# A change to a kernel

A Trainium2 kernel in raw Bass. Each change is traced through the code before it is run; then its result is given, and at the end why.

## The inputs

From the reference program:

~~~python
D_MODEL = 1024
BATCH = 1
SEQ = 1024
DEPTH = 1
ATTN_PATTERNS = ((128, 1), (512, 4), (2048, 16))
N_GROUPS_A = 3
HEADS_PER_GROUP = 4
N_HEADS_A = N_GROUPS_A * HEADS_PER_GROUP
HEAD_DIM_A = 128
D_ATTN = N_HEADS_A * HEAD_DIM_A
D_ATTN_OUT = HEADS_PER_GROUP * HEAD_DIM_A
BLOCK_A = 128
N_HEADS_B = 8
HEAD_DIM_K = 128
HEAD_DIM_V = 128
D_KEY_B = N_HEADS_B * HEAD_DIM_K
D_VAL_B = N_HEADS_B * HEAD_DIM_V
CONV_WIDTH = 4
CHUNK = 64
N_BRANCHES = 2
D_FF = ((8 * D_MODEL // 3 + 255) // 256) * 256
EPS = 1e-6
IN_SPLITS = (D_ATTN, D_ATTN, D_ATTN, D_KEY_B, D_KEY_B, D_VAL_B, D_VAL_B, N_HEADS_B, N_HEADS_B, N_BRANCHES * D_MODEL)
D_IN = 3 * D_ATTN + 2 * D_KEY_B + 2 * D_VAL_B + 2 * N_HEADS_B + N_BRANCHES * D_MODEL
kernel_name = 'hybrid_dilated_swa_gated_deltanet'
_drawn_inputs = setup_inputs
def setup_inputs(seed: int = 0) -> dict:
    key = jax.random.key(seed)
    ks = jax.random.split(key, 16)
    f32 = jnp.float32
    def nrm(k, shape, fan_in):
        return jax.random.normal(k, shape, f32) * (fan_in ** -0.5)
    def gain(k, shape):
        return 1.0 + 0.02 * jax.random.normal(k, shape, f32)
    x = jax.random.normal(ks[0], (BATCH, SEQ, D_MODEL), f32)
    a_log = jnp.log(jax.random.uniform(ks[4], (DEPTH, N_HEADS_B), f32, minval=1.0, maxval=16.0))
    dt = jnp.exp(jax.random.uniform(ks[5], (DEPTH, N_HEADS_B), f32, minval=math.log(1e-3), maxval=math.log(1e-1)))
    dt_bias = dt + jnp.log(-jnp.expm1(-dt))
    return {
        'x': x,
        'norm_mix': gain(ks[1], (DEPTH, D_MODEL)),
        'w_in': nrm(ks[2], (DEPTH, D_MODEL, D_IN), D_MODEL),
        'conv_w': nrm(ks[3], (DEPTH, CONV_WIDTH, 2 * D_KEY_B + D_VAL_B), CONV_WIDTH),
        'a_log': a_log,
        'dt_bias': dt_bias,
        'dn_norm': gain(ks[6], (DEPTH, HEAD_DIM_V)),
        'w_proj_attn': nrm(ks[7], (DEPTH, D_ATTN_OUT, D_MODEL), D_ATTN_OUT),
        'w_proj_delta': nrm(ks[8], (DEPTH, D_VAL_B, D_MODEL), D_VAL_B),
        'w_out': nrm(ks[9], (DEPTH, D_MODEL, D_MODEL), D_MODEL),
        'norm_ffn': gain(ks[10], (DEPTH, D_MODEL)),
        'w_gate': nrm(ks[11], (DEPTH, D_MODEL, D_FF), D_MODEL),
        'w_up': nrm(ks[12], (DEPTH, D_MODEL, D_FF), D_MODEL),
        'w_down': nrm(ks[13], (DEPTH, D_FF, D_MODEL), D_FF),
        'norm_final': gain(ks[14], (D_MODEL,)),
    }
def setup_inputs(seed=0):
    import zlib
    import numpy as np
    out = dict(_drawn_inputs(seed))
    spreads = {}
    factors = {'norm_mix': 4.163, 'dn_norm': 8.0, 'norm_ffn': 13.329, 'norm_final': 8.234}
    for name, (base, spread) in spreads.items():
        noise = np.random.default_rng([zlib.crc32(name.encode()), seed]).standard_normal(out[name].shape)
        drawn = base * np.exp(spread * noise) if base else spread * noise
        out[name] = jnp.asarray(drawn.astype(out[name].dtype))
    for name, factor in factors.items():
        out[name] = (out[name] * factor).astype(out[name].dtype)
    return out
~~~

## The kernel

This version passes the check below. Parts that the changes do not touch are left out, as marked.

~~~python
import math
from contextlib import ExitStack
import numpy as np
import concourse.bass as bass
from concourse import mybir
F32 = mybir.dt.float32
F32R = mybir.dt.float32r
I32 = mybir.dt.int32
U8 = mybir.dt.uint8
ALU = mybir.AluOpType
ACT = mybir.ActivationFunctionType
AXX = mybir.AxisListType.X
ds = bass.ds
P = 128
S = 1024
D = 1024
KT = D // P
HALF = 512
NSLOT = 4
DILATION = (1, 4, 16)
NHA = 12
# ... lines 22 to 28 stand in the diff
COL_QA, COL_KA, COL_VA = 0, D_ATTN, 2 * D_ATTN
COL_QD = 3 * D_ATTN
# ... lines 31 to 34 left out
PASSES = ((0, 0), (0, 1), (1, 0))
def wait(eng, sem, value):
    if isinstance(value, int) and value <= 0:
        return
    eng.wait_ge(sem, value)
def build(nc, x, norm_mix, w_in, conv_w, a_log, dt_bias, dn_norm, w_proj_attn, w_proj_delta,
          w_out, norm_ffn, w_gate, w_up, w_down, norm_final, out):
    ctx = ExitStack()
    with ctx:
        place = [nc.sbuf_base + (-nc.sbuf_base) % 64]
        def at(name, shape, dt, offset):
            return nc.alloc_sbuf_tensor_at(name, shape, dt, offset=offset)
        passed = {}
        def wait_alone(eng, s_, value):
            if isinstance(value, int) and value <= 0:
                return
            eng.wait_ge(s_, value)
            if not isinstance(value, int):
                if eng not in passed:
                    passed[eng] = sem(f"passed{len(passed)}")
                eng.sem_inc(passed[eng], 1)
# ... lines 56 to 62 left out
        def sem(name):
            return ctx.enter_context(nc.semaphore(name))
# ... lines 65 to 73 left out
        norm_ffn_c = keep("norm_ffn_c", [P, KT])
        norm_final_c = keep("norm_final_c", [P, KT])
# ... lines 76 to 80 left out
        for slot in range(2):
            raw.append(keep(f"raw{slot}", [P, KT, P]))
            wpart.append([keep(f"w_hi{slot}", [P, KT, P], F32R), keep(f"w_lo{slot}", [P, KT, P], F32R)])
        slot2 = place[0]
        raw.append(keep("raw2", [P, KT, P]))
        wpart.append([keep("w_hi2", [P, KT, P], F32R), keep("w_lo2", [P, KT, P], F32R)])
# ... lines 87 to 93 stand in the diff
        h_t = at("h_t", [P, KT, S], F32, work + 65536)
        assert work + 98304 <= nc.sbuf_usable_end, (work, nc.sbuf_usable_end)
        bank = [ctx.enter_context(nc.psum_tensor(f"bank{i}", [P, HALF], F32)) for i in range(8)]
        D0, D1, X0, X1, Y0, Y1, Z0, Z1 = range(8)
        scr_stat = nc.dram_tensor("scr_stat", [3, 2 * S], F32).ap()
        scr_rows = nc.dram_tensor("scr_rows", [3, NHB, S], F32).ap()
        scr_branch = nc.dram_tensor("scr_branch", [(NSLOT + NHB) * P, S], F32).ap()
        scr_gate = nc.dram_tensor("scr_gate", [2 * D, S], F32).ap()
        raw_loaded = [sem(f"raw_loaded{i}") for i in range(3)]
        weights_split = sem("weights_split")
        projected = sem("projected")
        consts = sem("consts")
        const_step = sem("const_step")
        params = sem("params")
        conv_loaded = sem("conv_loaded")
        class Phase:
            def __init__(self, base, per, period, used):
                self.base, self.per, self.period, self.used = base, per, period, used
            def tile(self, it, i):
                return self.per * it + (self.base + i)
# ... lines 114 to 121 stand in the diff
            base += per * iters
            used += per * iters // period
        def load_weights(sp, phase, it, i, src):
            n = phase.tile(it, i)
            wait_alone(sp, weights_split, n + (FREE - phase.period + 1))
            slot = i % phase.period
            sp.dma_start(raw[slot][:, 0:src.shape[1], :], src).then_inc(raw_loaded[slot], 16)
        def split_weights(pool, phase, it, i, kt=KT):
            n, slot = phase.tile(it, i), i % phase.period
            hi, lo = wpart[slot]
            pool.wait_ge(raw_loaded[slot], phase.use(it, i) * 16)
            wait_alone(pool, projected, n * 2 + 2 * (FREE - phase.period + 1))
            nc.gpsimd.tensor_copy(hi[:, 0:kt, :], raw[slot][:, 0:kt, :])
            pool.drain()
            nc.gpsimd.tensor_tensor(lo[:, 0:kt, :], raw[slot][:, 0:kt, :], hi[:, 0:kt, :].bitcast(F32),
                                    ALU.subtract).then_inc(weights_split, 1)
        def dense_k(pe, phase, it, i, half, k, kt, dst, rhs, free=None, closed=True):
            n, slot = phase.tile(it, i), i % phase.period
            if k == 0:
                if half == 0:
                    pe.wait_ge(weights_split, n + (FREE + 1))
                if free is not None:
                    wait(pe, *free)
            for wp, ap in PASSES:
                last = nc.tensor.matmul(bank[dst][:, :], wpart[slot][wp][:, k, :],
                                        rhs[ap][:, k, half * HALF:(half + 1) * HALF],
                                        start=k == 0 and (wp, ap) == PASSES[0],
                                        stop=closed and k == kt - 1 and (wp, ap) == PASSES[-1])
            if k == kt - 1 and closed:
                last.then_inc(projected, 1)
        def done(phase, it, i, half):
            return phase.tile(it, i) * 2 + (2 * FREE + half + 1)
        def w_cols(w, col, kt=KT):
            return w.rearrange("(k p) n -> p k n", p=P)[:, 0:kt, ds(col, P)]
# ... lines 156 to 175 left out
        x_turned = sem("x_turned")
        x_weighted, x_high, x_low = sem("x_weighted"), sem("x_high"), sem("x_low")
# ... lines 178 to 180 left out
        x_load = [sem(f"x_load{i}") for i in range(KT)]
# ... lines 182 to 445 left out
        scored, scaled, maxed, exped = sem("scored"), sem("scaled"), sem("maxed"), sem("exped")
# ... lines 447 to 712 left out
        def segment(eng, s, g, dense, side, side_s, mix=None, extra=None):
# ... lines 714 to 747 left out
        OB = ((D0, D1), (Y0, Y1))
# ... lines 749 to 955 left out
        for n_ in range(8):
# ... lines 957 to 1289 left out
        def delta_iteration(eng, h, dense, own, side, mix=None):
            conv, silu, square, rows_, prepare = own
# ... lines 1292 to 1321 left out
        def load_rows(act, h):
# ... lines 1323 to 1325 left out
            for j in range(3):
                src = scr_rows[j][ds(h, 1), :] if not isinstance(h, int) else scr_rows[j][h:h + 1, :]
# ... lines 1328 to 1330 left out
        def store_delta(sp, h):
            sp.wait_ge(dl["out"], h + 1)
            sp.dma_start(scr_branch[ds(h * P + NSLOT * P, P), :], z_now[:, :]).then_inc(dl["stored"], 16)
        def delta_sp(sp):
            def step(h):
                for i, c in enumerate((COL_QD, COL_KD, COL_VD, COL_Z)):
                    load_weights(sp, ph["delta"], h, i, w_cols(w_in2, h * P + c))
                    if i == 1 and not isinstance(h, int):
                        store_delta(sp, h - 2)
            step(0)
            step(1)
# ... lines 1342 to 1351 stand in the diff
        def out_sp(sp):
            def x_columns(it, i):
                sp.dma_start(x_tile[i][:, :, :],
                             x[0].rearrange("(c p) n -> p c n", p=P)[:, :, ds((it * 2 + i) * P, P)]).then_inc(x_here[i], 16)
            for i in range(2):
                load_weights(sp, ph["out"], 0, i, w_cols(w_out[0], i * P))
# ... lines 1358 to 1363 stand in the diff
                    sp.wait_ge(projected, done(ph["out"], it - 1, i, 1))
                    x_columns(it, i)
        def out_pe(pe):
            def product(it, i, half, k, free):
                dense_k(pe, ph["out"], it, i, half, k, KT, OB[i][half], act_in, free, closed=False)
            def residual(it, i, half):
# ... lines 1370 to 1374 left out
                last.then_inc(projected, 1)
# ... lines 1376 to 1392 left out
        def out_act(act):
            def step(it):
                for i in range(2):
                    for half in range(2):
                        act.wait_ge(projected, done(ph["out"], it, i, half))
                        hs = slice(half * HALF, (half + 1) * HALF)
                        b = bank[OB[i][half]]
# ... lines 1400 to 1411 stand in the diff
                    for half in range(2):
                        hs = slice(half * HALF, (half + 1) * HALF)
                        dve.wait_ge(h_squared, it * 4 + (half + 2 * i + 1))
                        v.tensor_tensor(sq_sum[:, hs], sq_sum[:, hs], sq_now[:, hs], ALU.add).then_inc(h_summed, 1)
                        dve.drain()
        def norm_pe(pe, count):
# ... lines 1418 to 1421 left out
            last.then_inc(n_sum, 1)
        def norm_act(act, number):
            act.wait_ge(n_sum, number)
            for half in range(2):
                nc.scalar.activation(rms[:, half * HALF:(half + 1) * HALF], bank[X0 + half][:, :], ACT.Ln,
# ... lines 1427 to 1597 stand in the diff
                    pe.wait_ge((f_scaled_act, f_scaled)[half], c - len(FB) + 1)
                for f in range(4):
                    last = nc.tensor.transpose(bank[FB[c % len(FB)][half]][:, f * P:(f + 1) * P],
                                               h_t[:, 4 * half + f, c * P:(c + 1) * P], ident[:, :])
                last.then_inc(f_turned_half[half], 1)
            pe.wait_ge(f_weighted, 2 * KT - 1)
            for c in range(len(FB)):
                turn(c, 0)
            pe.wait_ge(f_summed, 2 * KT)
# ... lines 1607 to 1609 left out
            last.then_inc(f_ones, 1)
            pe.wait_ge(f_weighted, 2 * KT)
            for c in range(len(FB)):
                turn(c, 1)
            for c in range(len(FB), KT):
# ... lines 1615 to 1637 stand in the diff
            for c in range(KT):
                sp.wait_ge(f_scaled, c + 1)
# ... lines 1640 to 1646 stand in the diff
            setup_sp(sp)
            attention_sp(sp)
            delta_sp(sp)
# ... lines 1650 to 1656 stand in the diff
            pool.sem_inc(weights_split, FREE)
# ... lines 1658 to 1665 left out
            with pool.Fori(0, NHB) as h:
                for i in range(4):
                    split_weights(pool, ph["delta"], h, i)
            gates_pool(pool)
            merge_pool(pool)
# ... lines 1671 to 1677 stand in the diff
            attention(pe, dense_att_pe, att_pe, nothing, decay_pe)
            delta_iteration(pe, 0, dense_delta_pe, [nothing] * 5, att_pe, nothing)
            pe.wait_ge(st_copied, 3 * NSLOT)
            pe.wait_ge(scaled, NP_SLOT * NSLOT)
# ... lines 1682 to 1685 left out
            gates_pe(pe)
# ... lines 1687 to 1693 stand in the diff
            setup_act(act)
# ... lines 1695 to 1698 left out
            mix_act_engine(act, NSLOT - 1, "end")
            gates_act(act)
            merge_act(act)
# ... lines 1702 to 1708 stand in the diff
            setup_vec(dve)
            dve.wait_ge(consts, 3)
            attention(dve, nothing, att_vec, mix_vec_engine, decay_vec)
            dve.wait_ge(projected, done(ph["attn"], NSLOT - 1, 8, 1))
# ... lines 1713 to 1719 left out
            gates_vec(dve)
# ... lines 1721 to 1727 stand in the diff
def kernel(**inputs):
# ... lines 1729 to 1732 left out
    for name in INS:
        a = np.ascontiguousarray(inputs[name])
        arrays[f"in_{name}"] = a
        args.append(nc.dram_tensor(f"in_{name}", a.shape, mybir.dt.from_np(a.dtype), kind="ExternalInput").ap())
# ... lines 1737 to 1740 left out
~~~

## The check

Each version is built for the chip and then run in the instruction-level simulator with its race detector on. The run must end, and the outputs must be finite and agree with the reference within bounds. A version can fail by a data race, a semaphore race, a deadlock, NaN or inf, wrong values, a read of memory that it has not written, or a refusal by the build. The simulator fills memory that was never written with NaN and refuses most reads of bytes that still belong to an earlier tile. The race detector takes semaphore waits and drains, with what follows from them, as order. Queue order serves between TensorE's matmuls and transposes, except in the row-tile case below; on another engine it does not order a compute instruction's write after an earlier compute instruction's read, whatever the distance. It also counts as data races, when nothing orders them, two engines on one PSUM bank and 32-partition quadrant, reads included; two matmuls from different row tiles of one tiling mode into one bank and quadrant; and two Pool instructions in which different Q7 cores both read or both write the same 16 partitions, the cores being counted from each operand's start partition. A wait on an engine's compute instruction covers its earlier compute instructions. Most reads of SBUF or PSUM bytes last written under another tensor's name are refused, padding included.

## Change 1, to the kernel above

~~~diff
--- before.py
+++ after.py
@@ -22,7 +22,7 @@
 NHB = 8
 NCH = S // P
 DFF = ((8 * D // 3 + 255) // 256) * 256
-FF_CHUNKS = (8, 8, DFF // P - 16)
+NFF = DFF // P
 EPS = 1e-6
 NEG = -1e30
 D_ATTN = NHA * P
@@ -87,7 +87,6 @@
         tmp = [at(f"tmp{i}", [P, S], F32, slot2 + 4096 * i) for i in range(3)]
         act_in = [keep("u_hi", [P, KT, S], F32R), keep("u_lo", [P, KT, S], F32R)]
         work = place[0]
-        v_region = [at("v_hi", [P, KT, S], F32R, work), at("v_lo", [P, KT, S], F32R, work + 32768)]
         NB = NSLOT + NHB
         branch = [at("b_hi", [P, NB, S], F32R, work), at("b_lo", [P, NB, S], F32R, work + 49152)]
         x_rows = at("x_rows", [P, KT, D], F32, work)
@@ -114,8 +113,6 @@
             def use(self, it, i):
                 return (self.per // self.period) * it + (self.used + i // self.period + 1)
         order = [("attn", 9, NSLOT, 3), ("delta", 4, NHB, 2), ("gates", 2, KT, 2), ("merge", 2, KT, 2), ("out", 2, KT // 2, 2)]
-        for c, n in enumerate(FF_CHUNKS):
-            order += [(f"up{c}", 2, n, 2), (f"down{c}", 2, KT // 2, 2)]
         ph, base, used = {}, 0, 0
         for name, per, iters, period in order:
             ph[name] = Phase(base, per, period, used)
@@ -1342,10 +1339,9 @@
             with sp.Fori(2, NHB) as h:
                 step(h)
         x_tile = [at(f"x_tile{i}", [P, KT, P], F32, work + 4096 * i) for i in range(2)]
-        sq_sum = at("sq_sum", [P, S], F32, work + 8192)
-        sq_now = at("sq_now", [P, S], F32, work + 12288)
-        rms = at("rms", [P, S], F32, work + 16384)
-        scaled_h = [at(f"scaled_h{i}", [P, S], F32, work + 20480 + 4096 * i) for i in range(2)]
+        sq_sum = at("sq_sum", [P, S], F32, work + 16384)
+        sq_now = at("sq_now", [P, S], F32, work + 20480)
+        rms = at("rms", [P, S], F32, slot2 + 8192)
         x_here = [sem(f"x_here{i}") for i in range(2)]
         h_squared, h_summed = sem("h_squared"), sem("h_summed")
         n_sum, n_rms, n_scaled, n_high, n_low = sem("n_sum"), sem("n_rms"), sem("n_scaled"), sem("n_high"), sem("n_low")
@@ -1358,6 +1354,8 @@
             sp.wait_ge(projected, done(ph["merge"], KT - 1, 1, 1))
             for i in range(2):
                 x_columns(0, i)
+            load_gate(sp, 0)
+            load_up(sp, 0)
             with sp.Fori(1, KT // 2) as it:
                 for i in range(2):
                     load_weights(sp, ph["out"], it, i, w_cols(w_out[0], (it * 2 + i) * P))
@@ -1400,12 +1398,20 @@
                         nc.scalar.activation(h_t[:, ds(it * 2 + i, 1), hs].rearrange("p a t -> p (a t)"), b[:, :], ACT.Copy)
                         wait(act, h_summed, it * 4 + (half + 2 * i - 1))
                         nc.scalar.activation(sq_now[:, hs], b[:, :], ACT.Square).then_inc(h_squared, 1)
+            for name in CAST_ORDER:
+                up_cast(act, 0, name)
             step(0)
             with act.Fori(1, KT // 2) as it:
                 step(it)
         def out_vec(dve):
             v = nc.vector
             v.memset(sq_sum[:, :], 0.0)
+            up_low(dve, 0, "a")
+            up_low(dve, 0, "c")
+            for i in range(4):
+                up_sum(dve, 0, i)
+            for name in CAST_ORDER[2:]:
+                up_low(dve, 0, name)
             dve.drain()
             with dve.Fori(0, KT // 2) as it:
                 for i in range(2):
@@ -1427,171 +1433,390 @@
                                      scale=1.0 / D, bias=EPS)
             act.drain()
             nc.scalar.activation(rms[:, :], rms[:, :], ACT.Exp, scale=-0.5).then_inc(n_rms, 1)
+        w0 = slot2 - 24576
+        T_NAMES = ("x11", "x21", "t2", "t1", "t3", "x22", "t4")
+        T_AT = dict(zip(T_NAMES, (w0, w0 + 16384, w0 + 36864, w0 + 53248, w0 + 69632, w0 + 86016, w0 + 102400)))
+        t_hi = {o: at(f"t_hi_{o}", [P, 4, HALF], F32R, T_AT[o]) for o in T_NAMES}
+        t_lo = {o: at(f"t_lo_{o}", [P, 4, HALF], F32R, T_AT[o] + 8192) for o in T_NAMES}
+        t_sum = {o: at(f"t_sum_{o}", [P, 4, HALF], F32, T_AT[o] + 8192) for o in T_NAMES}
+        PRODUCTS = (("a", "x11", 0), ("c", "x21", 1), ("s2", "t2", 0), ("s1", "t1", 1),
+                    ("s3", "t3", 0), ("s4", "x22", 1), ("d", "t4", 0))
+        W_AT = w0 + 131072
+        p_hi = {m[0]: at(f"p_hi_{m[0]}", [P, 4, P], F32R, W_AT + 4096 * i) for i, m in enumerate(PRODUCTS)}
+        p_lo = {m[0]: at(f"p_lo_{m[0]}", [P, 4, P], F32R, W_AT + 4096 * i + 2048) for i, m in enumerate(PRODUCTS)}
+        p_sum = {m[0]: at(f"p_sum_{m[0]}", [P, 4, P], F32, W_AT + 4096 * i + 2048) for i, m in enumerate(PRODUCTS)}
+        raw_gate = at("raw_gate", [P, KT, P], F32, W_AT + 28672)
+        raw_up = at("raw_up", [P, KT, P], F32, W_AT + 32768)
+        OUT_AT = w0 + 118784
+        gate_out = [[at(f"gate_out{b}{i}", [P, HALF], F32, OUT_AT + 6144 * b + 2048 * i) for i in range(2)] for b in range(2)]
+        up_out = [at(f"up_out{b}", [P, HALF], F32, OUT_AT + 6144 * b + 4096) for b in range(2)]
+        scr_v = nc.dram_tensor("scr_v", [DFF, S], F32).ap()
+        PART = {"a": raw_gate[:, 0:4, :], "c": raw_gate[:, 4:8, :], "d": raw_up[:, 4:8, :],
+                "s1": p_sum["s1"][:, :, :], "s2": p_sum["s2"][:, :, :], "s3": p_sum["s3"][:, :, :],
+                "s4": p_sum["s4"][:, :, :]}
+        SUMS = (("s1", raw_up[:, 0:4, :], raw_up[:, 4:8, :], ALU.add),
+                ("s2", p_sum["s1"][:, :, :], raw_gate[:, 0:4, :], ALU.subtract),
+                ("s3", raw_gate[:, 0:4, :], raw_up[:, 0:4, :], ALU.subtract),
+                ("s4", raw_gate[:, 4:8, :], p_sum["s2"][:, :, :], ALU.subtract))
+        CAST_ORDER = ("a", "c", "s1", "s2", "s3", "s4", "d")
+        PLACE = {name: i for i, name in enumerate(CAST_ORDER)}
+        BEFORE = {m[0]: i for i, m in enumerate(PRODUCTS)}
+        up = {x_: sem("up_" + x_) for x_ in ("raw_gate", "raw_up", "sum", "high", "low", "done", "copied", "added", "silu", "v")}
+        up_stored = [sem(f"up_stored{b}") for b in range(2)]
+        def load_gate(sp, q):
+            wait_alone(sp, up["sum"], q * 4)
+            sp.dma_start(raw_gate[:, :, :], w_cols(w_gate[0], q * P)).then_inc(up["raw_gate"], 16)
+        def load_up(sp, q):
+            wait_alone(sp, up["low"], q * 7)
+            sp.dma_start(raw_up[:, :, :], w_cols(w_up[0], q * P)).then_inc(up["raw_up"], 16)
+        def up_cast(act, q, name):
+            if name in ("a", "c"):
+                act.wait_ge(up["raw_gate"], q * 16 + 16)
+            elif name == "d":
+                act.wait_ge(up["raw_up"], q * 16 + 16)
+            else:
+                act.wait_ge(up["sum"], q * 4 + int(name[1]))
+            wait(act, up["done"], q * 7 + (BEFORE[name] - 6))
+            nc.scalar.activation(p_hi[name][:, :, :], PART[name], ACT.Copy).then_inc(up["high"], 1)
+        def up_sum(dve, q, i):
+            name, first, second, op = SUMS[i]
+            if name in ("s2", "s4"):
+                dve.drain()
+            dve.wait_ge(up["raw_gate"], q * 16 + 16)
+            dve.wait_ge(up["raw_up"], q * 16 + 16)
+            wait(dve, up["done"], q * 7 + (BEFORE[name] - 6))
+            nc.vector.tensor_tensor(p_sum[name][:, :, :], first, second, op).then_inc(up["sum"], 1)
+        def up_low(dve, q, name):
+            dve.wait_ge(up["high"], q * 7 + (PLACE[name] + 1))
+            nc.vector.tensor_tensor(p_lo[name][:, :, :], PART[name], p_hi[name][:, :, :].bitcast(F32),
+                                    ALU.subtract).then_inc(up["low"], 1)
         def norm_split_act(act):
-            for k in range(KT):
-                act.wait_ge(n_scaled, k + 1)
-                nc.scalar.activation(act_in[0][:, k, :], scaled_h[k % 2][:, :], ACT.Copy).then_inc(n_high, 1)
+            def cast(o, number):
+                act.wait_ge(n_scaled, number)
+                nc.scalar.activation(t_hi[o][:, :, :], t_sum[o][:, :, :], ACT.Copy).then_inc(n_high, 1)
+            for number, o in enumerate(("x11", "t1", "x22", "t2", "x21", "t4", "t3")):
+                cast(o, number + 1)
+                if o == "x21":
+                    up_step_act(act, 0, 0, 0)
         def norm_split_vec(dve):
             v = nc.vector
+            def scaled(o, k_half, t_half):
+                hs = slice(t_half * HALF, (t_half + 1) * HALF)
+                for kk in range(4):
+                    k = 4 * k_half + kk
+                    last = v.scalar_tensor_tensor(t_sum[o][:, kk, :], h_t[:, k, hs], norm_ffn_c[:, k:k + 1], rms[:, hs],
+                                                  ALU.mult, ALU.mult)
+                return last
+            def less(o, first, second):
+                dve.drain()
+                v.tensor_tensor(t_sum[o][:, :, :], t_sum[first][:, :, :], t_sum[second][:, :, :],
+                                ALU.subtract).then_inc(n_scaled, 1)
+            def low(o, number):
+                dve.wait_ge(n_high, number)
+                v.tensor_tensor(t_lo[o][:, :, :], t_sum[o][:, :, :], t_hi[o][:, :, :].bitcast(F32),
+                                ALU.subtract).then_inc(n_low, 1)
             dve.wait_ge(n_rms, 1)
-            for k in range(KT + 1):
-                if k < KT:
-                    v.scalar_tensor_tensor(scaled_h[k % 2][:, :], h_t[:, k, :], norm_ffn_c[:, k:k + 1], rms[:, :],
-                                           ALU.mult, ALU.mult).then_inc(n_scaled, 1)
-                if k:
-                    dve.wait_ge(n_high, k)
-                    v.tensor_tensor(act_in[1][:, k - 1, :], scaled_h[(k - 1) % 2][:, :],
-                                    act_in[0][:, k - 1, :].bitcast(F32), ALU.subtract).then_inc(n_low, 1)
-                    dve.drain()
-        ff = {x_: sem("ff_" + x_) for x_ in ("silu", "mult", "high", "low", "added")}
-        FF_BEFORE = [0]
-        for n_ in FF_CHUNKS:
-            FF_BEFORE.append(FF_BEFORE[-1] + n_)
-        def ffn_sp(sp):
-            for c, n in enumerate(FF_CHUNKS):
-                with sp.Fori(0, n) as j:
-                    for i, w in enumerate((w_gate[0], w_up[0])):
-                        load_weights(sp, ph[f"up{c}"], j, i, w_cols(w, (j + FF_BEFORE[c]) * P))
-                with sp.Fori(0, KT // 2) as it:
-                    for i in range(2):
-                        rows_ = w_down[0][FF_BEFORE[c] * P:FF_BEFORE[c + 1] * P, :]
-                        load_weights(sp, ph[f"down{c}"], it, i, w_cols(rows_, (it * 2 + i) * P, n))
-        def ffn_pool(pool):
-            for c, n in enumerate(FF_CHUNKS):
-                with pool.Fori(0, n) as j:
-                    split_weights(pool, ph[f"up{c}"], j, 0)
-                    split_weights(pool, ph[f"up{c}"], j, 1)
-                with pool.Fori(0, KT // 2) as it:
-                    split_weights(pool, ph[f"down{c}"], it, 0, n)
-                    split_weights(pool, ph[f"down{c}"], it, 1, n)
-        def ffn_pe(pe):
-            for c, n in enumerate(FF_CHUNKS):
-                b = FF_BEFORE[c]
-                def up(j):
-                    for half in range(2):
-                        for k in range(KT):
-                            free = (ff["silu"], (j + b) * 2 + (half - 1))
-                            if isinstance(j, int) and j == 0:
-                                wait(pe, ff["added"], 16 * c)
-                            dense_k(pe, ph[f"up{c}"], j, 0, half, k, KT, D0 + half, act_in, free)
-                    for half in range(2):
-                        for k in range(KT):
-                            dense_k(pe, ph[f"up{c}"], j, 1, half, k, KT, Y0 + half, act_in,
-                                    (ff["mult"], (j + b) * 2 + (half - 1)))
-                if c:
-                    up(0)
+            scaled("x11", 0, 0).then_inc(n_scaled, 1)
+            scaled("t3", 0, 1)
+            less("t1", "t3", "x11")
+            low("x11", 1)
+            scaled("x22", 1, 1).then_inc(n_scaled, 1)
+            less("t2", "x22", "t1")
+            scaled("x21", 1, 0).then_inc(n_scaled, 1)
+            less("t4", "x21", "t2")
+            low("x21", 5)
+            low("t2", 5)
+            low("t1", 5)
+            up_step_vec(dve, 0, 0, 1)
+            less("t3", "x22", "t3")
+            low("t3", 7)
+            low("x22", 7)
+            low("t4", 7)
+        UP_BANKS = ((D0, D1), (Y0, Y1))
+        def up_pe(pe):
+            def pair(it, b):
+                p7, p3, p2 = it * 14 + 7 * b, it * 6 + 3 * b, it * 4 + 2 * b
+                for i, (name, o, side) in enumerate(PRODUCTS):
+                    pe.wait_ge(up["low"], p7 + (PLACE[name] + 1))
+                    if isinstance(it, int) and b == 0:
+                        pe.wait_ge(n_low, i + 1)
+                    if i == 0:
+                        wait(pe, up["v"], p2 - 3)
+                    elif i == 1:
+                        wait(pe, up["added"], p3 - 3)
+                    elif i in (2, 4, 5):
+                        pe.wait_ge(up["copied"], p3 + {2: 1, 4: 2, 5: 3}[i])
+                    else:
+                        pe.wait_ge(up["added"], p3 + {3: 1, 6: 2}[i])
+                    dst = bank[UP_BANKS[b][side]]
+                    for kk in range(4):
+                        for wp, ap in PASSES:
+                            last = nc.tensor.matmul(dst[:, :], (p_hi, p_lo)[wp][name][:, kk, :], (t_hi, t_lo)[ap][o][:, kk, :],
+                                                    start=i in (0, 1, 3) and kk == 0 and (wp, ap) == PASSES[0],
+                                                    stop=kk == 3 and (wp, ap) == PASSES[-1], skip_group_check=i in (2, 4, 5, 6))
+                    last.then_inc(up["done"], 1)
+            pair(0, 0)
+            pair(0, 1)
+            with pe.Fori(1, NFF // 2) as it:
+                pair(it, 0)
+                pair(it, 1)
+        def up_step_act(act, it, b, i, last=False):
+            f = nc.scalar.activation
+            p7, p3 = it * 14 + 7 * b, it * 6 + 3 * b
+            q = it * 2 + (b + 1)
+            first_bank, second_bank = bank[UP_BANKS[b][0]], bank[UP_BANKS[b][1]]
+            if i in (0, 2, 3):
+                act.wait_ge(up["done"], p7 + (i + 1))
+                if i == 0:
+                    wait(act, up_stored[b], it * 32)
+                dst = {0: gate_out[b][0], 2: gate_out[b][1], 3: up_out[b]}[i]
+                src = second_bank if i == 3 else first_bank
+                f(dst[:, :], src[:, :], ACT.Copy).then_inc(up["copied"], 1)
+            if i in (1, 5):
+                act.wait_ge(up["added"], p3 + {1: 1, 5: 3}[i])
+                t = gate_out[b][i // 5]
+                f(t[:, :], t[:, :], ACT.Silu).then_inc(up["silu"], 1)
+            if not last:
+                for name in {1: ("a",), 3: ("c",), 4: ("s1", "s2"), 5: ("s3", "s4"), 6: ("d",)}.get(i, ()):
+                    up_cast(act, q, name)
+        def up_step_vec(dve, it, b, i, last=False):
+            v = nc.vector
+            p7, p3, p2 = it * 14 + 7 * b, it * 6 + 3 * b, it * 4 + 2 * b
+            q = it * 2 + (b + 1)
+            first_bank, second_bank = bank[UP_BANKS[b][0]], bank[UP_BANKS[b][1]]
+            if i in (1, 4, 5):
+                dve.wait_ge(up["done"], p7 + (i + 1))
+                dve.wait_ge(up["copied"], p3 + {1: 1, 4: 3, 5: 3}[i])
+                t = {1: gate_out[b][0], 4: up_out[b], 5: gate_out[b][1]}[i]
+                src = first_bank if i == 4 else second_bank
+                v.tensor_tensor(t[:, :], t[:, :], src[:, :], ALU.add).then_inc(up["added"], 1)
+            if i == 6:
+                dve.wait_ge(up["done"], p7 + 7)
+                dve.wait_ge(up["silu"], p2 + 1)
+                v.tensor_tensor(gate_out[b][0][:, :], gate_out[b][0][:, :], first_bank[:, :], ALU.mult).then_inc(up["v"], 1)
+                dve.drain()
+                dve.wait_ge(up["silu"], p2 + 2)
+                v.tensor_tensor(gate_out[b][1][:, :], gate_out[b][1][:, :], up_out[b][:, :], ALU.mult).then_inc(up["v"], 1)
+            if last:
+                return
+            if i == 2:
+                up_low(dve, q, "a")
+            elif i == 3:
+                up_sum(dve, q, 0)
+                up_sum(dve, q, 1)
+            elif i == 4:
+                up_low(dve, q, "c")
+                up_sum(dve, q, 2)
+            elif i == 5:
+                up_sum(dve, q, 3)
+                up_low(dve, q, "s1")
+                up_low(dve, q, "s2")
+            elif i == 6:
+                for name in ("s3", "s4", "d"):
+                    up_low(dve, q, name)
+        def up_act(act):
+            for i in range(1, 7):
+                up_step_act(act, 0, 0, i)
+            for i in range(7):
+                up_step_act(act, 0, 1, i)
+            with act.Fori(1, NFF // 2 - 1) as it:
+                for b in range(2):
+                    for i in range(7):
+                        up_step_act(act, it, b, i)
+            for b in range(2):
+                for i in range(7):
+                    up_step_act(act, NFF // 2 - 1, b, i, last=b == 1)
+                    if b == 1 and i >= 3:
+                        v_cast(act, i - 3)
+        def up_vec(dve):
+            for i in range(2, 7):
+                up_step_vec(dve, 0, 0, i)
+            for i in range(1, 7):
+                up_step_vec(dve, 0, 1, i)
+            with dve.Fori(1, NFF // 2 - 1) as it:
+                for b in range(2):
+                    for i in range(1, 7):
+                        up_step_vec(dve, it, b, i)
+            for b in range(2):
+                for i in range(1, 7):
+                    up_step_vec(dve, NFF // 2 - 1, b, i, last=b == 1)
+                    if b == 1 and i >= 3:
+                        v_low(dve, i - 3)
+        def up_store(sp, it, b):
+            for half in range(2):
+                wait_alone(sp, up["v"], it * 4 + (2 * b + half + 1))
+                sp.dma_start(scr_v[ds(it * (2 * P) + b * P, P), half * HALF:(half + 1) * HALF],
+                             gate_out[b][half][:, :]).then_inc(up_stored[b], 16)
+        def up_sp(sp):
+            load_gate(sp, 1)
+            load_up(sp, 1)
+            with sp.Fori(0, NFF // 2 - 1) as it:
+                for b in range(2):
+                    load_gate(sp, it * 2 + (b + 2))
+                    up_store(sp, it, b)
+                    load_up(sp, it * 2 + (b + 2))
+            up_store(sp, NFF // 2 - 1, 0)
+        NA, NB_PART = 14, 7
+        v_hi = [at(f"v_hi{o}", [P, 2, S], F32R, T_AT[n]) for o, n in enumerate(T_NAMES)]
+        v_lo = [at(f"v_lo{o}", [P, 2, S], F32R, T_AT[n] + 8192) for o, n in enumerate(T_NAMES)]
+        v_in = [at(f"v_in{o}", [P, 2, S], F32, T_AT[n] + 8192) for o, n in enumerate(T_NAMES)]
+        DOWN_AT = ((W_AT + 28672, W_AT, W_AT + 4096), (W_AT + 32768, W_AT + 8192, W_AT + 12288),
+                   (W_AT + 16384, W_AT + 20480, W_AT + 24576), (OUT_AT, OUT_AT + 4096, OUT_AT + 8192))
+        dn_raw = [at(f"dn_raw{i}", [P, KT, P], F32, DOWN_AT[i][0]) for i in range(4)]
+        dn_part = [[at(f"dn_hi{i}", [P, KT, P], F32R, DOWN_AT[i][1]), at(f"dn_lo{i}", [P, KT, P], F32R, DOWN_AT[i][2])]
+                   for i in range(4)]
+        dn = {x_: sem("dn_" + x_) for x_ in ("split", "done", "added", "high", "low")}
+        dn_loaded = [sem(f"dn_loaded{i}") for i in range(4)]
+        v_loaded = x_load[0:7]
+        V_BEFORE = 16
+        DN_BANKS = (((X0, X1), (Z0, Z1)), ((D0, D1), (Y0, Y1)))
+        UNITS = [(2 * fp + i, NB_PART * part, NB_PART) for fp in range(4) for part in range(2) for i in range(2)]
+        UNITS += [(2 * fp + i, NA, NFF - NA) for fp in range(4) for i in range(2)]
+        LAST_UP = 7 * (NFF - 1)
+        UNIT_FREE = (LAST_UP + 2, LAST_UP + 4, LAST_UP + 7)
+        def load_unit(sp, n):
+            f, k0, kt = UNITS[n]
+            if n >= 4:
+                sp.wait_ge(dn["split"], n - 3)
+            elif n < 2:
+                sp.wait_ge(up["low"], 7 * NFF)
+            elif n == 2:
+                sp.wait_ge(up["done"], LAST_UP + 5)
+            else:
+                for b in range(2):
+                    sp.wait_ge(up_stored[b], 16 * NFF)
+            sp.dma_start(dn_raw[n % 4][:, 0:kt, :], w_cols(w_down[0][k0 * P:(k0 + kt) * P, :], f * P, kt)).then_inc(dn_loaded[n % 4], 16)
+        def load_v(sp, first, o):
+            if first == 0:
+                sp.wait_ge(up["done"], LAST_UP + o + 1)
+                if o == 0:
+                    for b in range(2):
+                        sp.wait_ge(up_stored[b], 16 * NA)
+            else:
+                sp.wait_ge(dn["done"], 28 if o < 3 else 32)
+                if o == 0:
+                    for b in range(2):
+                        sp.wait_ge(up_stored[b], 16 * NFF)
+            sp.dma_start(v_in[o][:, :, :], scr_v[(first + 2 * o) * P:(first + 2 * o + 2) * P, :].rearrange("(a p) t -> p a t", p=P)).then_inc(v_loaded[o], 16)
+        def down_sp(sp):
+            for o in range(7):
+                if o < 2:
+                    load_unit(sp, o)
+                load_v(sp, 0, o)
+            load_unit(sp, 2)
+            up_store(sp, NFF // 2 - 1, 1)
+            load_unit(sp, 3)
+            for n in range(4, 24):
+                load_unit(sp, n)
+                if n >= 16 and n < 20:
+                    load_v(sp, NA, n - 16)
+        def down_pool(pool):
+            for n, (f, k0, kt) in enumerate(UNITS):
+                pool.wait_ge(dn_loaded[n % 4], 16 * (n // 4) + 16)
+                if n < 3:
+                    pool.wait_ge(up["done"], UNIT_FREE[n])
+                elif n == 3:
+                    for b in range(2):
+                        pool.wait_ge(up_stored[b], 16 * NFF)
                 else:
-                    for k in range(KT - 2):
-                        pe.wait_ge(n_low, k + 1)
+                    pool.wait_ge(dn["done"], 2 * (n - 3))
+                hi, lo = dn_part[n % 4]
+                nc.gpsimd.tensor_copy(hi[:, 0:kt, :], dn_raw[n % 4][:, 0:kt, :])
+                pool.drain()
+                nc.gpsimd.tensor_tensor(lo[:, 0:kt, :], dn_raw[n % 4][:, 0:kt, :], hi[:, 0:kt, :].bitcast(F32),
+                                        ALU.subtract).then_inc(dn["split"], 1)
+        def v_cast(act, o, chunk_=0):
+            act.wait_ge(v_loaded[o], V_BEFORE + 16 * chunk_ + 16)
+            nc.scalar.activation(v_hi[o][:, :, :], v_in[o][:, :, :], ACT.Copy).then_inc(dn["high"], 1)
+        def v_low(dve, o, chunk_=0):
+            dve.wait_ge(dn["high"], 7 * chunk_ + o + 1)
+            nc.vector.tensor_tensor(v_lo[o][:, :, :], v_in[o][:, :, :], v_hi[o][:, :, :].bitcast(F32),
+                                    ALU.subtract).then_inc(dn["low"], 1)
+        def down_pe(pe):
+            for g in range(8):
+                chunk_, fp = g // 4, g % 4
+                first_unit = 16 * chunk_ + (2 if chunk_ else 4) * fp
+                if g == 1:
+                    pe.wait_ge(up["v"], 2 * NFF)
+                    pe.wait_ge(up["added"], 3 * NFF)
+                parts = (NFF - NA,) if chunk_ else (NB_PART, NB_PART)
+                for part, kt in enumerate(parts):
+                    n = first_unit + 2 * part
+                    k0 = NB_PART * part
+                    for k in range(kt):
+                        if fp == 0 and (k0 + k) % 2 == 0:
+                            pe.wait_ge(dn["low"], 7 * chunk_ + (k0 + k) // 2 + 1)
+                        elif fp == 0 and k == 0 and part:
+                            pe.wait_ge(dn["low"], (k0 + k) // 2 + 1)
                         for i in range(2):
+                            if k == 0:
+                                pe.wait_ge(dn["split"], n + i + 1)
                             for half in range(2):
-                                dense_k(pe, ph["up0"], 0, i, half, k, KT, OB[i][half], act_in)
-                    for i in range(2):
-                        for k in range(KT - 2, KT):
-                            if i == 0:
-                                pe.wait_ge(n_low, k + 1)
-                            for half in range(2):
-                                dense_k(pe, ph["up0"], 0, i, half, k, KT, OB[i][half], act_in)
-                with pe.Fori(1, n) as j:
-                    up(j)
-                def down(it):
-                    for i in range(2):
-                        for half in range(2):
-                            for k in range(n):
-                                if isinstance(it, int) and i == 0 and half == 0:
-                                    pe.wait_ge(ff["low"], (b + k + 1) * 2)
-                                m = 16 * c + it * 4
-                                free = (ff["added"], it * 4 + (16 * c + half + 2 * i - 3)) if not (isinstance(it, int) and it == 0) \
-                                    else (ff["mult"], (b + n) * 2)
-                                dense_k(pe, ph[f"down{c}"], it, i, half, k, n, OB[i][half], v_region, free)
-                down(0)
-                with pe.Fori(1, KT // 2) as it:
-                    down(it)
-        def ffn_act(act):
-            def up(b, c, j):
+                                if part == 0 and k == 0:
+                                    wait(pe, dn["added"], 4 * (g - 2) + 2 * i + half + 1)
+                                for wp, ap in PASSES:
+                                    end = k == kt - 1 and (wp, ap) == PASSES[-1]
+                                    last = nc.tensor.matmul(bank[DN_BANKS[g % 2][i][half]][:, :], dn_part[(n + i) % 4][wp][:, k, :],
+                                                            (v_hi, v_lo)[ap][(k0 + k) // 2][:, (k0 + k) % 2, half * HALF:(half + 1) * HALF],
+                                                            start=part == 0 and k == 0 and (wp, ap) == PASSES[0],
+                                                            stop=part == len(parts) - 1 and end)
+                                    if end:
+                                        last.then_inc(dn["done"], 1)
+        def down_add(dve, g):
+            before = 8 * g + 4 if g < 4 else 4 * g + 16
+            for i in range(2):
                 for half in range(2):
-                    hs = slice(half * HALF, (half + 1) * HALF)
-                    m = (j + b) * 2 + half
-                    act.wait_ge(projected, done(ph[f"up{c}"], j, 0, half))
-                    wait(act, ff["mult"], m - 1)
-                    nc.scalar.activation(tmp[0][:, hs], bank[D0 + half][:, :], ACT.Silu).then_inc(ff["silu"], 1)
-                if c and isinstance(j, int) and j == 0:
-                    act.wait_ge(projected, done(ph[f"down{c - 1}"], KT // 2 - 1, 1, 1))
-                for half in range(2):
-                    hs = slice(half * HALF, (half + 1) * HALF)
-                    m = (j + b) * 2 + half
-                    act.wait_ge(ff["mult"], m + 1)
-                    nc.scalar.activation(v_region[0][:, ds(j, 1), hs].rearrange("p a t -> p (a t)"), tmp[1][:, hs],
-                                         ACT.Copy).then_inc(ff["high"], 1)
-            for c, n in enumerate(FF_CHUNKS):
-                up(FF_BEFORE[c], c, 0)
-                with act.Fori(1, n) as j:
-                    up(FF_BEFORE[c], c, j)
-            final_square_act(act, 0)
-            with act.Fori(1, KT // 2) as it:
-                final_square_act(act, it)
-        def ffn_vec(dve):
-            v = nc.vector
-            def up(b, c, j):
-                for half in range(2):
-                    hs = slice(half * HALF, (half + 1) * HALF)
-                    m = (j + b) * 2 + half
-                    dve.wait_ge(ff["silu"], m + 1)
-                    dve.wait_ge(projected, done(ph[f"up{c}"], j, 1, half))
-                    wait(dve, ff["high"], m - 1)
-                    v.tensor_tensor(tmp[1][:, hs], tmp[0][:, hs], bank[Y0 + half][:, :], ALU.mult).then_inc(ff["mult"], 1)
-                for half in range(2):
-                    hs = slice(half * HALF, (half + 1) * HALF)
-                    m = (j + b) * 2 + half
-                    dve.wait_ge(ff["high"], m + 1)
-                    v.tensor_tensor(v_region[1][:, ds(j, 1), hs].rearrange("p a t -> p (a t)"), tmp[1][:, hs],
-                                    v_region[0][:, ds(j, 1), hs].rearrange("p a t -> p (a t)").bitcast(F32),
-                                    ALU.subtract).then_inc(ff["low"], 1)
-                dve.drain()
-            def down(c, it):
-                for i in range(2):
-                    for half in range(2):
-                        dve.wait_ge(projected, done(ph[f"down{c}"], it, i, half))
-                        hf = h_t[:, ds(it * 2 + i, 1), half * HALF:(half + 1) * HALF].rearrange("p a t -> p (a t)")
-                        v.tensor_tensor(hf, hf, bank[OB[i][half]][:, :], ALU.add).then_inc(ff["added"], 1)
-                        if c == LAST:
-                            final_sum_vec(dve, it, i, half)
-            for c, n in enumerate(FF_CHUNKS):
-                up(FF_BEFORE[c], c, 0)
-                with dve.Fori(1, n) as j:
-                    up(FF_BEFORE[c], c, j)
-                if c == LAST:
-                    v.memset(f_sum[:, :], 0.0)
-                    dve.drain()
-                with dve.Fori(0, KT // 2) as it:
-                    down(c, it)
-        assert FF_CHUNKS[-1] <= KT - 2
-        f_sum = at("f_sum", [P, S], F32, work + 57344)
-        f_now = at("f_now", [P, S], F32, work + 61440)
-        f_rms = at("f_rms", [P, KT], F32, work + 28672)
+                    dve.wait_ge(dn["done"], before + 2 * i + half + 1)
+                    hf = h_t[:, 2 * (g % 4) + i, half * HALF:(half + 1) * HALF]
+                    nc.vector.tensor_tensor(hf, hf, bank[DN_BANKS[g % 2][i][half]][:, :], ALU.add).then_inc(dn["added"], 1)
+                    if g >= 4:
+                        final_sum_vec(dve, g - 4, i, half)
+        def down_act(act):
+            for o in range(4, 7):
+                v_cast(act, o)
+            for o in range(4):
+                v_cast(act, o, 1)
+            for fp in range(4):
+                final_square_act(act, fp)
+        def down_vec(dve):
+            for o in range(4, 7):
+                v_low(dve, o)
+            for g in range(3):
+                down_add(dve, g)
+            for o in range(3):
+                v_low(dve, o, 1)
+            down_add(dve, 3)
+            nc.vector.memset(f_sum[:, :], 0.0)
+            v_low(dve, 3, 1)
+            dve.drain()
+            for g in range(4, 8):
+                down_add(dve, g)
+        f_sum = at("f_sum", [P, S], F32, T_AT["t4"])
+        f_now = at("f_now", [P, S], F32, T_AT["t4"] + 4096)
+        f_rms = at("f_rms", [P, KT], F32, T_AT["t4"] + 8192)
         NOUT = 6
-        out_rows = [at(f"out_rows{i}", [P, D], F32, work + 32768 + 4096 * i) for i in range(NOUT)]
-        f_turned_half = [sem("f_turned0"), sem("f_turned1")]
-        f_sq, f_summed, f_ones, f_rstd, f_scaled = (
-            sem("f_sq"), sem("f_summed"), sem("f_ones"), sem("f_rstd"), sem("f_scaled"))
+        out_rows = [at(f"out_rows{i}", [P, D], F32, T_AT[("x11", "x21", "t2")[i // 2]] + 4096 * (i % 2)) for i in range(NOUT)]
+        f_turned_half = [x_turned, x_weighted]
+        TURNED_BEFORE = 2 * KT
+        f_sq, f_summed, f_scaled = sem("f_sq"), sem("f_summed"), sem("f_scaled")
+        f_ones, f_rstd = n_sum, n_rms
         f_scaled_act, f_weighted = sem("f_scaled_act"), sem("f_weighted")
-        f_stored = [sem(f"f_stored{i}") for i in range(NOUT)]
-        LAST = len(FF_CHUNKS) - 1
+        f_stored = [*dn_loaded, *up_stored]
+        STORED_BEFORE = [16 * 6] * 4 + [16 * NFF] * 2
         FB = ((D0, D1), (Y0, Y1), (Z0, Z1))
-        def final_square_act(act, it):
+        def final_square_act(act, fp):
             for i in range(2):
                 for half in range(2):
                     hs = slice(half * HALF, (half + 1) * HALF)
-                    act.wait_ge(ff["added"], it * 4 + (16 * LAST + half + 2 * i + 1))
-                    wait(act, f_summed, it * 4 + (half + 2 * i - 1))
-                    nc.scalar.activation(f_now[:, hs], h_t[:, ds(it * 2 + i, 1), hs].rearrange("p a t -> p (a t)"),
-                                         ACT.Square).then_inc(f_sq, 1)
-        def final_sum_vec(dve, it, i, half):
+                    act.wait_ge(dn["added"], fp * 4 + (16 + half + 2 * i + 1))
+                    wait(act, f_summed, fp * 4 + (half + 2 * i - 1))
+                    nc.scalar.activation(f_now[:, hs], h_t[:, 2 * fp + i, hs], ACT.Square).then_inc(f_sq, 1)
+        def final_sum_vec(dve, fp, i, half):
             hs = slice(half * HALF, (half + 1) * HALF)
-            dve.wait_ge(f_sq, it * 4 + (half + 2 * i + 1))
+            dve.wait_ge(f_sq, fp * 4 + (half + 2 * i + 1))
             nc.vector.tensor_tensor(f_sum[:, hs], f_sum[:, hs], f_now[:, hs], ALU.add).then_inc(f_summed, 1)
-            hf = h_t[:, ds(it * 2 + i, 1), hs].rearrange("p a t -> p (a t)")
-            nc.vector.tensor_scalar(hf, hf, norm_final_c[:, ds(it * 2 + i, 1)], None, ALU.mult).then_inc(f_weighted, 1)
+            hf = h_t[:, 2 * fp + i, hs]
+            nc.vector.tensor_scalar(hf, hf, norm_final_c[:, 2 * fp + i:2 * fp + i + 1], None, ALU.mult).then_inc(f_weighted, 1)
         def final_pe(pe):
             def turn(c, half):
                 if c >= len(FB):
@@ -1615,23 +1840,23 @@
                 for half in range(2):
                     turn(c, half)
         def final_act(act):
-            act.wait_ge(f_ones, 1)
+            act.wait_ge(f_ones, 2)
             nc.scalar.activation(f_rms[:, :], bank[X0][:, 0:KT], ACT.Ln, scale=1.0 / D, bias=EPS)
             act.drain()
             nc.scalar.activation(f_rms[:, :], f_rms[:, :], ACT.Exp, scale=-0.5).then_inc(f_rstd, 1)
-            act.wait_ge(f_rstd, 1)
+            act.wait_ge(f_rstd, 2)
             for c in range(KT):
-                act.wait_ge(f_turned_half[0], c + 1)
+                act.wait_ge(f_turned_half[0], TURNED_BEFORE + c + 1)
                 if c >= NOUT:
-                    act.wait_ge(f_stored[c - NOUT], 16)
+                    act.wait_ge(f_stored[c - NOUT], STORED_BEFORE[c - NOUT] + 16)
                 nc.scalar.activation(out_rows[c % NOUT][:, 0:HALF], bank[FB[c % len(FB)][0]][:, :], ACT.Copy,
                                      scale=f_rms[:, c:c + 1]).then_inc(f_scaled_act, 1)
         def final_vec(dve):
-            dve.wait_ge(f_rstd, 1)
+            dve.wait_ge(f_rstd, 2)
             for c in range(KT):
-                dve.wait_ge(f_turned_half[1], c + 1)
+                dve.wait_ge(f_turned_half[1], TURNED_BEFORE + c + 1)
                 if c >= NOUT:
-                    dve.wait_ge(f_stored[c - NOUT], 16)
+                    dve.wait_ge(f_stored[c - NOUT], STORED_BEFORE[c - NOUT] + 16)
                 nc.vector.tensor_scalar(out_rows[c % NOUT][:, HALF:D], bank[FB[c % len(FB)][1]][:, :],
                                         f_rms[:, c:c + 1], None, ALU.mult).then_inc(f_scaled, 1)
         def final_sp(sp):
@@ -1640,7 +1865,7 @@
                 sp.wait_ge(f_scaled_act, c + 1)
                 sp.dma_start(out[0, c * P:(c + 1) * P, :], out_rows[c % NOUT][:, :]).then_inc(f_stored[c % NOUT], 16)
             for i in range(NOUT):
-                sp.wait_ge(f_stored[i], 32 if i + NOUT < KT else 16)
+                sp.wait_ge(f_stored[i], STORED_BEFORE[i] + (32 if i + NOUT < KT else 16))
         block = ctx.enter_context(nc.Block())
         @block.sync
         def _(sp):
@@ -1650,7 +1875,8 @@
             gates_sp(sp)
             merge_sp(sp)
             out_sp(sp)
-            ffn_sp(sp)
+            up_sp(sp)
+            down_sp(sp)
             final_sp(sp)
         @block.gpsimd
         def _(pool):
@@ -1671,7 +1897,7 @@
             with pool.Fori(0, KT // 2) as it:
                 for i in range(2):
                     split_weights(pool, ph["out"], it, i)
-            ffn_pool(pool)
+            down_pool(pool)
         @block.tensor
         def _(pe):
             setup_pe(pe)
@@ -1687,7 +1913,8 @@
             merge_pe(pe)
             out_pe(pe)
             norm_pe(pe, 4 * KT // 2)
-            ffn_pe(pe)
+            up_pe(pe)
+            down_pe(pe)
             final_pe(pe)
         @block.scalar
         def _(act):
@@ -1702,7 +1929,8 @@
             out_act(act)
             norm_act(act, 1)
             norm_split_act(act)
-            ffn_act(act)
+            up_act(act)
+            down_act(act)
             final_act(act)
         @block.vector
         def _(dve):
@@ -1721,7 +1949,8 @@
             merge_vec(dve)
             out_vec(dve)
             norm_split_vec(dve)
-            ffn_vec(dve)
+            up_vec(dve)
+            down_vec(dve)
             final_vec(dve)
 INS = ["x", "norm_mix", "w_in", "conv_w", "a_log", "dt_bias", "dn_norm", "w_proj_attn", "w_proj_delta",
        "w_out", "norm_ffn", "w_gate", "w_up", "w_down", "norm_final"]
~~~

### Trace

1. Hunks in order.
 - `FF_CHUNKS` becomes `NFF`. `v_region` and the ffn phases leave `order`.
 - `sq_sum`, `sq_now` and `rms` move. `scaled_h` goes.
 - `out_sp`, `out_act` and `out_vec` gain the first gate/up load, casts, sums and lows (`raw_gate`, `raw_up`, `p_*`, semaphores `up[...]`).
 - New `t_*` and `p_*` tiles, and gate/up as seven products on D0, D1, Y0, Y1. v goes through DRAM `scr_v`.
 - The down product runs over 24 units in `dn_raw` and `dn_part`, with banks X, Z, D, Y.
 - `f_*` buffers move. `x_turned`, `x_weighted`, `n_sum`, `n_rms`, `x_load`, `dn_loaded` and `up_stored` are reused with offsets. The engine blocks call the new functions.

2. Addresses from `w0`, the start of `raw0`.
 - `slot2` = 24576, `u_hi` = 36864, `u_lo` = 69632, `work` = 102400, `h_t` = 167936.
 - The t tiles of 16384 bytes lie at 0, 16384, 36864, 53248, 69632, 86016 and 102400, ending at 118784.
 - `OUT_AT` runs 118784..131072 and `p_*` 131072..159744. `raw_gate` ends at 163840 and `raw_up` at 167936, exactly where `h_t` starts.
 - `rms` fills 32768..36864, the gap between x21 and t2. No tile overlaps another that is live beside it.

3. Is the algebra right? With A = (gate k0, gate k1; up k0, up k1), S1=A21+A22, S2=S1-A11, S3=A11-A21 and S4=A12-S2. T1=B12-B11, T2=B22-T1, T3=B22-B12 and t4=x21-t2.
 - The first bank holds P1, then P1+S2T2, then +S3T3, then +A22·t4, which is up at t0.
 - The second bank holds A12·B21, restarts at i=3 with S1T1, then adds S4·B22.
 - The copies and adds at i=0..5 give gate t0, gate t1 and up t1. The values are correct.

4. PSUM order in `up_pe`, pair m.
 - i=2 waits copied 3m+1, i=3 added 3m+1, i=4 copied 3m+2, i=5 copied 3m+3, i=6 added 3m+2. Each is the last reader of that bank.
 - Reuse of a bank set two pairs later waits v 2m-3 and added 3m-3. Both match the last reads.
 - `start` at i=0, 1, 3 clears only its own bank.

5. Weight buffers.
 - `q * 7 + (BEFORE[name] - 6)` is the completion of the same product for q-1.
 - `load_gate` waits sum 4q, after lows a and c on the vector queue. `load_up` waits low 7q.
 - At the last trip `it`=9, b=1 the load is q=21=NFF-1.
 - For the last pair, `v_cast(0)` at i=3 needs `load_v(0,0)`: done 148 and stores 224. The queue has no cycle there.

6. Down phase.
 - UNITS are 16 of kt 7 and 8 of kt 8. `done` rises by 2 per unit, so pool's `2 * (n - 3)` frees unit n-4.
 - `down_add` starts from 8g+4 for g<4 and 4g+16 after, so g=4 starts at 32.
 - The second v load waits 28 for o<3 and 32 for o=3. Part 0 ends use of v0..v2 and part 1 still reads v3, so both counts hold.
 - The v counts in `high` and `low` are 7 then 11. `UNIT_FREE` 2, 4, 7 match the p slots taken.

7. Within the vector engine: does anything order in-place low writes after earlier reads? `t_sum` and `t_lo` share bytes at `T_AT[o] + 8192`. The queue runs `scaled("x11", 0, 0).then_inc(n_scaled, 1)`, `scaled("t3", 0, 1)`, `less("t1", "t3", "x11")`, `low("x11", 1)`.
 - `less` drains first, then its `tensor_tensor` reads `t_sum["x11"]` and raises `n_scaled` to 2.
 - `low` executes `dve.wait_ge(n_high, number)` with number 1, then writes `t_lo["x11"]` over those bytes.
 - n_high 1 comes from the scalar cast of x11, which waited only n_scaled 1. That increment precedes `less`. So the wait does not imply that the subtraction has read x11.
 - No drain stands between them; the only drain precedes the read.
 - The check does not take vector queue order for a write after an earlier read. The pair is unordered on every run.

8. Do the other lows show the same gap?
 - `low("t1", 5)`: the reader `less("t2", "x22", "t1")` has number 4, and n_high 5 implies n_scaled 5. It is covered.
 - `low("x21", 5)`: the reader `less("t4", "x21", "t2")` is number 6, and n_high 5 implies only 5. It is not covered, and neither is `low("t2", 5)` against the same reader.
 - `low("x22", 7)` and `low("t3", 7)` are covered by 7.

9. The weight side. `p_sum` and `p_lo` share bytes.
 - s4 reads `p_sum["s2"]` as sum 4, then `up_low(dve, q, "s2")` writes those bytes after high 7q+4.
 - The cast of s2 waited sum 4q+2 only. In `out_vec`, `up_sum(dve, 0, 3)` is followed by the lows of s1 and s2 with no drain between. This repeats the gap, and comes earlier in the program than step 7.
 - s2's read of `p_sum["s1"]` is closed by the drain before s4.
 - The removed `norm_split_vec` and `ffn_vec` each ended a round in `dve.drain()`, which closed such pairs there.

10. Could the wait in step 9 be covered at q=0 by something else? The scalar queue casts a, c, s1, s2 with `sum` 1 and 2 before s3 and s4. High 4 is raised right after sum 2, so the vector wait can pass with sum 4 unmet. Nothing closes it.

11. Final phase.
 - `f_sum` and `f_now` lie over v6, last read at done 32, which `down_add(3)` waits for.
 - `f_ones` and `f_rstd` wait 2 after one earlier increment each. `f_stored` starts at 96 or 352, as counted: 6 loads of 16, and 22 stores of 16.
 - TURNED_BEFORE of 16 and V_BEFORE of 16 rest on setup lines left out, as does the semaphore total, which grows by 6.

12. Weighing. The values, counts and banks hold as printed, and no cycle was found. What stands open are write-after-read pairs on the vector engine. The first is the s2 low over the bytes s4 reads in `out_vec`, then x11, x21 and t2 in `norm_split_vec`. They depend on no data or timing under the check's rule, so a data race is the forecast. The unseen setup counts behind TURNED_BEFORE and V_BEFORE would matter only later in the run.

Verdict before the run: it fails with a data race (chance of passing: 22 in 100).

### Result

The version passed the check. It also gave the right result on a Trainium2 chip.

## Why change 1 passed

A near version failed with a data race:

~~~text
PsumBankConflict: PSUM bank conflict (core 0): PE WRITE(bank5) and the earlier DVE READ(bank5) both use PSUM bank 5, partitions 0-31, and nothing orders them: the earlier instruction is DVE instruction #1304 and engine PE is only synchronized with DVE instructions through #1302.
Prior Instruction I-9473 : DVE TensorTensor wait:S[up_copied]>=66 out=[dt.float32@gate_out11_204_set:[[512, 128], [1, 512]]] in=[dt.float32@gate_out11_204_set:[[512, 128], [1, 512]], dt.float32@bank5_set:[[512, 128], [1, 512]]] op=AluOpType.add  update:S[up_added]++1
[cut]
~~~

From that version to this one:

~~~diff
--- before.py
+++ after.py
@@ -1670,5 +1670,5 @@
         v_loaded = x_load[0:7]
         V_BEFORE = 16
-        DN_BANKS = (((D0, D1), (Y0, Y1)), ((X0, X1), (Z0, Z1)))
+        DN_BANKS = (((X0, X1), (Z0, Z1)), ((D0, D1), (Y0, Y1)))
         UNITS = [(2 * fp + i, NB_PART * part, NB_PART) for fp in range(4) for part in range(2) for i in range(2)]
         UNITS += [(2 * fp + i, NA, NFF - NA) for fp in range(4) for i in range(2)]
@@ -1737,4 +1737,7 @@
                 chunk_, fp = g // 4, g % 4
                 first_unit = 16 * chunk_ + (2 if chunk_ else 4) * fp
+                if g == 1:
+                    pe.wait_ge(up["v"], 2 * NFF)
+                    pe.wait_ge(up["added"], 3 * NFF)
                 parts = (NFF - NA,) if chunk_ else (NB_PART, NB_PART)
                 for part, kt in enumerate(parts):
~~~

The easiest place to break is the handover from `up_pe` to `down_pe`. For the last pair (`it` 10, b 1) p3 is 63. The vector add at i=5 waits copied 66, reads Y1 (bank5) and raises `added` to 66. TensorE's last product waits only `added` 65, so nothing in `up_pe` orders it after that read.

The near version gave group 0 the banks D0, D1, Y0, Y1. The message shows exactly this: PE WRITE(bank5) against the add with `wait:S[up_copied]>=66` on gate_out11. Here `DN_BANKS` gives group 0 X0, X1, Z0, Z1. Group 1, the first on D and Y, waits `up["v"]` for 44 and `up["added"]` for 66. The v wait also covers the last multiply's read of Y0. Group 0's own waits on `dn["low"]` reach 7, and that low follows both reads on the vector queue, so under the check's rule the move of banks alone already gives the order and these two waits repeat it.

The rule, from the check, is that two engines on one bank and quadrant need an order; the PSUM page makes it a hardware error too.

The vector-engine pairs blamed in steps 7 to 9 are really in this version and no printed wait orders them, yet the run reports none. In each, the later `tensor_tensor` also reads the very bytes it overwrites. That this is why they are accepted is only likely; no message shows it.

The trace in hindsight. Steps 7 to 9 traced the waits correctly: `low("x11", 1)`, `low("x21", 5)`, `low("t2", 5)` and the low of s2 are not covered. Step 7's "unordered on every run" and step 12's forecast then turned the check's worded rule into an expected report, and the verdict rests on it. Neither weighed that the low instruction itself reads the same bytes in place. The passing version contains all these pairs, so the result contradicts that conclusion.

The real risk was visited by no step. Step 4 checked reuse only inside `up_pe`, step 6 checked `done` counts but not `DN_BANKS`, and step 12 still said the banks hold. Setting `added` 3m+2 of product i=6 (65) beside the vector add that makes 66, then reading `if g == 1:` and `DN_BANKS`, would have shown both the danger and its closing.

Step 9 is right that the removed drains closed write-after-read pairs: the next write of `tmp[1]` or of a `scaled_h` tile came after a low that read it. Those lows were not in place, however, since they wrote `v_region[1]` and `act_in[1]`.

To carry over. When a new phase takes over PSUM banks, compare the last reader's semaphore value with the last value TensorE waited for, bank by bank. Where a later vector instruction reads the same bytes it overwrites in place, treat an earlier same-engine read as a doubt, not a certain reported race.
